# A change to a kernel

A Trainium2 kernel in raw Bass. Each change is traced through the code before it is run; then its result is given, and at the end why.

## The inputs

From the reference program:

~~~python
D_MODEL = 1024
BATCH = 1
SEQ = 256
DEPTH = 2
CHUNK = 64
EPS = 1e-6
CONV_CH = D_MODEL // 2
CONV_WIDTH = 31
GLA_HEADS = 4
GLA_DK = D_MODEL // 16
GLA_DV = D_MODEL // 8
GLA_GATE_RANK = 16
GLA_GATE_TAU = 16.0
FOX_HEADS = 16
FOX_HD = D_MODEL // FOX_HEADS
Q_BLOCK = 128
PEER_HEADS = 8
PEER_NKEYS = 128
PEER_N = PEER_NKEYS * PEER_NKEYS
PEER_QDIM = 256
PEER_TOPK = 16
PEER_TOKEN_BLOCK = 128
EVEN_IN = 2 * CONV_CH + 2 * GLA_HEADS * GLA_DK + 2 * GLA_HEADS * GLA_DV + GLA_GATE_RANK
ODD_IN = 3 * FOX_HEADS * FOX_HD + FOX_HEADS
DEPTH_2 = 1
N_Q_HEADS = 8
N_KV_HEADS = 2
HEAD_DIM = 64
Q_GROUP = N_Q_HEADS // N_KV_HEADS
ATT_WIDTH = N_Q_HEADS * HEAD_DIM
KV_WIDTH = N_KV_HEADS * HEAD_DIM
WINDOW = 128
ATT_BLOCK = 128
SGU_WIDTH = D_MODEL // 2
SGU_GROUPS = 8
SGU_GROUP_DIM = SGU_WIDTH // SGU_GROUPS
SGU_CHUNK = 128
N_BRANCHES = 2
IN_WIDTH = ATT_WIDTH + 2 * KV_WIDTH + 2 * SGU_WIDTH + N_BRANCHES * D_MODEL
D_FF = 256 * ((8 * D_MODEL // 3 + 255) // 256)
def setup_inputs(seed=0):
    out = dict(first_inputs(seed))
    for name, value in second_inputs(seed + 1).items():
        if name != "x":
            out[name + "_2"] = value
    return out
def setup_inputs(seed=0):
    import zlib
    import numpy as np
    out = dict(_drawn_inputs(seed))
    spreads = {}
    factors = {'ev_conv_ln_b': 4.533,
     'ev_gate_b': 2.918,
     'od_q_norm_g': 4.445,
     'od_k_norm_g': 4.658,
     'ffn_norm': 3.79,
     'q_norm_2': 8.0,
     'k_norm_2': 8.0,
     'sinks_2': 115.264,
     'sgu_norm_2': 5.371,
     'conv_b_2': 4.786,
     'b_s_2': 3.157,
     'ffn_norm_2': 2.836}
    for name, (base, spread) in spreads.items():
        noise = np.random.default_rng([zlib.crc32(name.encode()), seed]).standard_normal(out[name].shape)
        drawn = base * np.exp(spread * noise) if base else spread * noise
        out[name] = jnp.asarray(drawn.astype(out[name].dtype))
    for name, factor in factors.items():
        out[name] = (out[name] * factor).astype(out[name].dtype)
    return out
~~~

## The kernel

This version passes the check below. Parts that the changes do not touch are left out, as marked.

~~~python
from contextlib import ExitStack
import numpy as np
import concourse.bass as bass
from concourse import mybir
F32 = mybir.dt.float32
F32R = mybir.dt.float32r
BF16 = mybir.dt.bfloat16
F16 = mybir.dt.float16
I32 = mybir.dt.int32
U16 = mybir.dt.uint16
U32 = mybir.dt.uint32
ALU = mybir.AluOpType
ACT = mybir.ActivationFunctionType
AX = mybir.AxisListType
P = 128
T = 256
# ... lines 17 to 20 left out
OUT_BANKS = (2, 0, 1, 3)
# ... lines 22 to 33 left out
CONV_CH, CONV_W = 512, 31
CC = CONV_CH // P
# ... lines 36 to 51 left out
def build(nc, a, out):
    ctx = ExitStack()
    with ctx:
# ... lines 55 to 58 left out
        bank = [ctx.enter_context(nc.psum_tensor(f"bank{i}", [P, 512], F32)) for i in range(8)]
# ... lines 60 to 67 left out
        ones = one[:, :].to_broadcast([P, P])
# ... lines 69 to 107 left out
        def b3(ap, n):
            return ap.rearrange("p (a b) -> p a b", a=n)
# ... lines 110 to 120 left out
        e_val, e_sig = carve(CC * T), carve(CC * T)
        UW = T + CONV_W - 1
        e_u = carve(CC * UW)
        e_conv, e_xc = carve(CC * T), carve(CC * T)
        tap_products = [sco[:, j * 4 * T:(j + 1) * 4 * T] for j in range(PAIR_SLOTS)]
        tap_sums = big[:, cursor[0] - 2 * CC * T:cursor[0]].rearrange("p (a n) -> p a n", a=2)[:, :, 2 * T:4 * T]
        last_pair = CONV_W // 2
        e_sq2, e_xn = e_sig, e_val
# ... lines 129 to 142 left out
        e_mu = big[:, at_zb:at_zb + 3 * T]
# ... lines 144 to 195 left out
        names = """gains_loaded ev_raw ev_squares ev_turned ev_tokens ev_blank ev_tables_loaded tables_loaded keys_loaded od_tables_loaded sb_tables_loaded stored
# ... lines 197 to 202 left out
            ev_expb ev_expk ev_dif ev_difexp ev_qk_level ev_level ev_level_in ev_kdec ev_kdec_turned ev_kdt
            ev_gate ev_r ev_chunk_sums ev_states ev_o ev_o_out ev_o_sq ev_o_sum ev_o_root ev_y
            ev_x_hi ev_x_lo y_hi y_lo
            conv_input conv_step tap_product tap_added ln_sum ln_centred ln_sq ln_var ln_root ln_normed ev_ya
# ... lines 207 to 214 left out
        POOL, DVE, WHOLE = range(3)
# ... lines 216 to 272 left out
        def _(sp):
# ... lines 274 to 276 left out
            def stream(name, array, count):
                k0, at = starts[name], 0
                def piece(j):
# ... lines 280 to 283 left out
                    if array == "ev_out":
                        half, pair = j // 4, 2 * (j % 4)
                        return a[array][pair:pair + 2, :, half * 512:(half + 1) * 512].rearrange("o p n -> p o n")
# ... lines 287 to 332 left out
        def _(pool):
# ... lines 334 to 346 left out
            step(pool.memset(e_u.rearrange("p (c t) -> p c t", c=CC)[:, :, 0:CONV_W - 1], 0.0))
# ... lines 348 to 359 left out
            def quadruple(layer, m, i=0):
# ... lines 361 to 364 left out
                for rows, at, n in ((e_rows, 0, 2), (g_parts[:, :], 2, PARTS)):
                    for r in range(n):
                        v = rows[:, r * T:(r + 1) * T][:, bass.ds(t0, GROUP_T)].rearrange("p (t o) -> p t o", o=1)
                        last = pool.tensor_copy(dst[:, at + r], v.to_broadcast([P, GROUP_T, QUAD]))
# ... lines 369 to 395 left out
            for layer in range(2):
# ... lines 397 to 409 left out
                if layer == 0:
# ... lines 411 to 418 left out
                    for p in range(PAIRS):
                        pool.wait_ge(g["fox_inv"], p + 1)
                        for first, keys, b in ((0, P, 0), (P, 2 * P, 1)):
                            v = pair_probs(p)[:, :, first:first + keys]
                            of_head = pair_sums(fx_inv, p)[:, b, :].rearrange("p (h o) -> p h o", o=1).to_broadcast([P, 2, keys])
# ... lines 424 to 448 left out
        def _(act):
# ... lines 450 to 471 left out
            def raw_norm(k, each, units):
                def square(j):
                    act.wait_ge(g["x_ready"], 4 * (k - 1) + j + 1)
                    A(sq[:, j * 512:(j + 1) * 512], xT[:, j * 512:(j + 1) * 512], ACT.Square).then_inc(g["norm_squared"], 1)
# ... lines 476 to 582 left out
            def products(first, end):
                for pair in range(first, end):
                    if pair > PAIR_SLOTS:
                        act.wait_ge(g["tap_added"], pair - PAIR_SLOTS)
                    for half in range(2 if pair < last_pair else 1):
                        w = 2 * pair + half
                        for c in (2, 3):
                            factor, u_at = cw[:, w * CC + c:w * CC + c + 1], c * UW + w
                            shifted = e_u[:, u_at:u_at + T]
                            to = slice((c - 2) * T, (c - 1) * T)
# ... lines 593 to 596 left out
                            else:
                                last = A(tap_products[pair % PAIR_SLOTS][:, half * 2 * T:(half + 1) * 2 * T][:, to], shifted, ACT.Copy, scale=factor)
# ... lines 599 to 604 left out
                    A(xgv[:, c, :], xv[:, c, :], ACT.Copy, scale=gains[:, G_EV * KC + c:G_EV * KC + c + 1]).then_inc(g["ev_raw"], 1)
            for j in range(4):
                A(e_y[:, j * 512:(j + 1) * 512], xT[:, j * 512:(j + 1) * 512], ACT.Square).then_inc(g["norm_squared"], 1)
            for j in range(4):
                act.wait_ge(g["ev_raw"], 2 * j + 2)
                A(xh[:, 2 * j:2 * j + 2, :], b3(xg[:, j * 512:(j + 1) * 512], 2), ACT.Copy).then_inc(g["ev_x_hi"], 1)
            act.dma_start(ev_small[:, 0:139], a["ev_small"]).then_inc(g["ev_tables_loaded"], 16)
            act.dma_start(w_gate2[0:RANK, :], a["w_gate2"]).then_inc(g["ev_tables_loaded"], 16)
            act.dma_start(qk_gain[:, :], a["qk_gain"]).then_inc(g["tables_loaded"], 16)
            act.dma_start(sinks[:, :], a["sinks"]).then_inc(g["tables_loaded"], 16)
            highs(EV_SPLIT[0] + 2)
            act.wait_ge(g["consts"], 1)
            act.wait_ge(g["norm_summed"], 1)
            roots([(rr, bank[4][:, 0:T])], D, "norm_log", "norm_root", G_EV)
            highs(EV_SPLIT[1])
            act.wait_ge(g["ev_z_in"], 2)
            A(e_az, e_zb, ACT.Abs).then_inc(g["act_step"], 1)
            act.wait_ge(g["act_step"], 1)
            A(e_az, e_az, ACT.Exp, scale=-1.0).then_inc(g["act_step"], 1)
            act.wait_ge(g["act_step"], 2)
            A(e_ln, e_az, ACT.Ln, bias=1.0).then_inc(g["ev_z_log"], 1)
            def gate(half):
                act.wait_ge(g["units_out"], 3 + 2 * half)
                v = e_sig[:, half * 512:(half + 1) * 512]
                A(v, v, ACT.Sigmoid).then_inc(g["ev_gate"], 1)
            gate(0)
            nc.scalar.preload_act_table(ACT.Exp)
            act.wait_ge(g["ev_decay_part"], 2)
            A(e_eb, e_b, ACT.Exp).then_inc(g["ev_expb"], 1)
            for lv in range(len(LEVELS)):
                act.wait_ge(g["ev_dif"], 2 * lv + 2)
                A(e_dif[lv], e_dif[lv], ACT.Exp).then_inc(g["ev_difexp"], 1)
            act.wait_ge(g["ev_fade"], 1)
            A(e_kd, e_kd, ACT.Exp).then_inc(g["ev_expk"], 1)
            nc.scalar.preload_act_table(ACT.Sigmoid)
            gate(1)
            act.wait_ge(g["ev_tables_loaded"], 32)
            act.wait_ge(g["conv_input"], 2)
            products(0, 7)
            def v_unit(j):
                act.wait_ge(g["pieces_used"], 15 + 2 * j)
                act.wait_ge(g["units_out"], 7 + j)
                act.wait_ge(g["ev_tokens"], 1)
                for b in range(TB):
                    last = A(token_major(e_v, 512, j)[:, b], unit_bank(7 + j)[:, b * T:(b + 1) * T], ACT.Copy,
                             scale=rr_tokens[:, b:b + 1])
                last.then_inc(g["units_out"], 1)
            v_unit(0)
            products(7, 10)
            v_unit(1)
            products(10, 11)
            highs(20)
            products(11, 13)
            highs(21)
            products(13, last_pair + 1)
            act.wait_ge(g["ev_kdec_turned"], 1)
            A(e_kdt, bank[6][:, :], ACT.Copy).then_inc(g["ev_kdt"], 1)
            def r_gate(r):
                act.wait_ge(g["units_out"], 10 + r)
                v = e_r[:, r * 512:(r + 1) * 512]
                A(v, v, ACT.Silu).then_inc(g["ev_r"], 1)
            def output(r):
                v = slice(r * 512, (r + 1) * 512)
                act.wait_ge(g["ev_o"], r + 1)
                A(e_o[:, v], bank[6 + r][:, :], ACT.Copy).then_inc(g["ev_o_out"], 1)
                act.wait_ge(g["ev_o_out"], r + 1)
                A(e_osq[:, v], e_o[:, v], ACT.Square).then_inc(g["ev_o_sq"], 1)
            def y_high(j, ready, value):
                act.wait_ge(g[ready], value)
# ... lines 674 to 694 stand in the diff
            act.wait_ge(g["ev_o_sum"], 2)
            roots([(e_orr[:, r * 512:(r + 1) * 512], bank[4 + r][:, :]) for r in range(2)], DV, "ev_o_log", "ev_o_root", 0)
            highs(25)
            y_high(2, "ev_y", 1)
            y_high(3, "ev_y", 2)
            u[0] = 11
            n[0] = 29
            highs(n[0] + 1)
            def experts(layer):
                raw_norm(1 + 2 * layer, layer == 1, 8)
                for s in range(8):
                    act.wait_ge(g["key_scored"], 8 * layer + s + 1)
                    A(sco[:, s * 512:(s + 1) * 512], bank[4 + s % 4][:, :], ACT.Copy).then_inc(g["scores_out"], 1)
                def gelu(s, i=0):
                    act.wait_ge(g["summed"], i * BODY + (NK * layer + 2 * s + 2))
                    v = big[:, bass.ds(i * BODY * T + s * 512, 512)]
                    A(v, v, ACT.Gelu).then_inc(g["units_out"], 1)
                def second_half(p, i=0):
                    act.wait_ge(g["pieces_used"], i * BODY + (of_u[layer] + p + 1))
                    A(half_at(p), expert_bank(p)[:, T:2 * T],
                      ACT.Copy).then_inc(g["copied"], 1)
                def gelus(first, count):
                    loops = count // UNITS
                    highs(n[0] + 3)
                    if loops:
                        with act.Fori(0, loops) as i:
                            for q in range(UNITS):
                                for j in range(2):
                                    second_half(2 * (first + q) + j, i)
                                    high(n[0] + 2 * q + 3 + j, i)
                                gelu(first + q, i)
                    n[0] += BODY * loops
                    nh[0] += BODY * loops
                    u[0] += count
                    for s in range(first + UNITS * loops, first + count):
                        for j in range(2):
                            second_half(2 * s + j)
                            n[0] += 1
                            highs(n[0] + 3)
                        gelu(s)
                nc.scalar.preload_act_table(ACT.Gelu)
                gelus(0, 28)
                nc.scalar.preload_act_table(ACT.Exp)
                highs(n[0] + 4)
                for tb in range(TB):
                    act.wait_ge(g["gate_shifted"], TB * layer + tb + 1)
                    v = slot3[:, (2 * TB + tb) * P:(2 * TB + tb + 1) * P]
                    A(v, v, ACT.Exp).then_inc(g["gate_exped"], 1)
                nc.scalar.preload_act_table(ACT.Gelu)
                gelus(28, 2)
                gelus(30, 33)
                second_half(NK - 2)
                n[0] += 1
                highs(n[0] + 3)
                act.wait_ge(g["x_freed"], layer + 1)
                act.wait_ge(g["gated"], 64 * layer + 32)
                first_v = n[0] + 1
                def v_chunk(k, i=0):
                    A(xh[:, (first_v + k) % RING, :], big[:, bass.ds(i * BODY * T + k * T, T)], ACT.Copy).then_inc(g["ax_hi"], 1)
                v_chunk(0)
                v_chunk(1)
                second_half(NK - 1)
                n[0] += 1
                u[0] += 1
                highs(n[0] + 3)
                gelu(NK // 2 - 1)
                v_chunk(2)
                for half in range(2):
                    if half:
# ... lines 764 to 876 left out
            def square(s):
                v = slice(s * 512, (s + 1) * 512)
                A(o_sq[:, v], o_qk[:, v], ACT.Square).then_inc(g["od_sq"], 1)
# ... lines 880 to 903 left out
            for s in range(3):
                A(s_sq[:, s * 512:(s + 1) * 512], s_qk[:, s * 512:(s + 1) * 512], ACT.Square).then_inc(g["sb_sq"], 1)
# ... lines 906 to 1020 left out
        def _(dve):
# ... lines 1022 to 1030 left out
            def low_pair(src, j):
                dve.wait_ge(g["x_hi_done"], 4 * xs[0] + j + 1)
                c = slice(2 * j, 2 * j + 2)
# ... lines 1034 to 1067 left out
            def raw_norm(k, first, work):
# ... lines 1069 to 1081 left out
                for kind, at in work:
# ... lines 1083 to 1093 left out
                    else:
                        dve.wait_ge(g["pieces_used"], n[0] + 2 * at + 2)
                        V.tensor_tensor(kind(at), b3(bank[(u[0] + at) % UNITS][:, :], 2),
                                        rr.rearrange("p (o t) -> p o t", o=1).to_broadcast([P, 2, T]),
# ... lines 1098 to 1133 left out
            def scaled(dst, unit, pieces):
                dve.wait_ge(g["pieces_used"], pieces)
                V.tensor_tensor(b3(dst, 2), b3(unit_bank(unit)[:, :], 2),
                                rr.rearrange("p (o t) -> p o t", o=1).to_broadcast([P, 2, T]), ALU.mult).then_inc(g["units_out"], 1)
# ... lines 1138 to 1186 left out
            def difference(lv):
                m = LEVELS[lv]
                lower, upper, b_lower, b_upper = both_halves(lv)[:4]
                ref = b_lower[:, :, m - 1:m].to_broadcast([P, 2 * T // (2 * m), m])
# ... lines 1191 to 1197 left out
            V.tensor_tensor(b3(e_kd, 2 * NCH), b8[:, :, CHUNK - 1:CHUNK].to_broadcast([P, 2 * NCH, CHUNK]), b8,
                            ALU.subtract).then_inc(g["ev_fade"], 1)
            cv, uv = b3(e_conv, CC), e_u.rearrange("p (c t) -> p c t", c=CC)
            def conv_input(half):
                dve.wait_ge(g["ev_gate"], half + 1)
                dve.wait_ge(g["units_out"], 4 if half else 2)
                pair = slice(2 * half, 2 * half + 2)
                V.tensor_tensor(uv[:, pair, CONV_W - 1:UW], b3(e_val, CC)[:, pair], b3(e_sig, CC)[:, pair],
# ... lines 1206 to 1209 left out
            def tap(c, w):
                if w:
                    dve.wait_ge(g["conv_step"], at_step[c])
                    ins = V.scalar_tensor_tensor(cv[:, c, :] if w == CONV_W - 1 else mixed[c], uv[:, c, w:w + T],
                                                 cw[:, w * CC + c:w * CC + c + 1], mixed[c], ALU.mult, ALU.add)
# ... lines 1215 to 1223 left out
            def first_taps(first, end):
                for w in range(first, end):
                    tap(0, w)
                    tap(1, w)
            atv = e_at.rearrange("p (r c t) -> p r c t", r=2, t=P)
            def take(at, lv):
                if at:
                    dve.wait_ge(g["ev_level_in"], 2 * at)
                else:
                    dve.wait_ge(g["ev_blank"], 1)
                    settle()
                for r in range(2):
                    dve.wait_ge(g["ev_level"], at + 1)
                    V.copy_predicated(atv[:, r], e_mask[:, lv * P:(lv + 1) * P].rearrange("p (o t) -> p o t", o=1).to_broadcast([P, 4, P]),
                                      b3(bank[4 + 2 * (at % 2) + r][:, :], 4)).then_inc(g["ev_level_in"], 1)
            def faded(lv):
                lower, upper = both_halves(lv)[:2]
                k_lower, q_upper = both_halves(lv)[4], both_halves(lv)[7]
                dve.wait_ge(g["ev_difexp"], lv + 1)
                V.tensor_tensor(lower, lower, k_lower, ALU.mult).then_inc(g["ev_qk_level"], 1)
                V.tensor_tensor(upper, upper, q_upper, ALU.mult).then_inc(g["ev_qk_level"], 1)
            conv_input(0)
            scaled(e_val[:, 512:1024], 3, 7)
            first_taps(0, 5)
            scaled(e_sig[:, 512:1024], 4, 9)
            first_taps(5, 6)
            conv_input(1)
            first_taps(6, 10)
            dve.wait_ge(g["pieces_used"], 11)
            V.scalar_tensor_tensor(b3(e_q, 2), b3(unit_bank(5)[:, :], 2), DK ** -0.5,
                                   rr.rearrange("p (o t) -> p o t", o=1).to_broadcast([P, 2, T]),
                                   ALU.mult, ALU.mult).then_inc(g["units_out"], 1)
            first_taps(10, 17)
            scaled(e_k, 6, 13)
            dve.wait_ge(g["units_out"], 7)
            for lv in range(6):
                faded(lv)
            dve.wait_ge(g["ev_expk"], 1)
            V.tensor_tensor(e_kd, e_k, e_kd, ALU.mult).then_inc(g["ev_kdec"], 1)
            dve.wait_ge(g["ev_expb"], 1)
            V.tensor_tensor(e_qb, e_q, e_eb, ALU.mult).then_inc(g["ev_kdec"], 1)
            first_taps(17, 18)
            take(0, 6)
            take(1, 0)
            first_taps(18, 26)
            take(2, 1)
            take(3, 2)
            first_taps(26, CONV_W)
            take(4, 3)
            take(5, 4)
            low(starts["ev_in"] + 19)
            low(starts["ev_in"] + 20)
            take(6, 5)
            dve.wait_ge(g["ev_chunk_sums"], 1)
            st = e_state.rearrange("p (c f n) -> p c f n", c=3, f=2)
            step(V.tensor_copy(st[:, 0], bank[7][:, 0:256].rearrange("p (f n) -> p f n", f=2)))
            settle()
            for c, src in ((1, bank[6][:, 0:256]), (2, bank[7][:, 256:512])):
                for f in range(2):
                    e = f * T + c * CHUNK + CHUNK - 1
                    step(V.scalar_tensor_tensor(st[:, c, f], st[:, c - 1, f], e_eb[:, e:e + 1], src[:, f * DV:(f + 1) * DV],
                                                ALU.mult, ALU.add))
                settle()
            V.memset(neg_row[:, 0:1], 0.0).then_inc(g["ev_states"], 1)
            dve.wait_ge(g["units_out"], 9)
            scaled(e_r[:, 0:512], 9, 19)
            scaled(e_r[:, 512:1024], 10, 21)
            dve.wait_ge(g["ln_sum"], 1)
            for c in range(CC):
                V.scalar_tensor_tensor(b3(e_xc, CC)[:, c, :], bank[3][:, 0:T], -1.0 / CONV_CH, cv[:, c, :],
# ... lines 1294 to 1302 stand in the diff
            low(starts["ev_out"] + 2)
            dve.wait_ge(g["ev_o_root"], 2)
            dve.wait_ge(g["ev_o_out"], 2)
            step(V.scalar_tensor_tensor(e_o, e_o, glag, e_orr, ALU.mult, ALU.mult))
            settle()
            for f in range(2):
                dve.wait_ge(g["ev_r"], f + 1)
                dst = e_y[:, (4 + 2 * f) * T:(6 + 2 * f) * T].rearrange("p (r t) -> p r t", r=2)
                gate = e_r[:, 2 * f * T:2 * (f + 1) * T].rearrange("p (r t) -> p r t", r=2)
                V.tensor_tensor(dst, e_o.rearrange("p (r f t) -> p f r t", r=2, f=2)[:, f], gate, ALU.mult).then_inc(g["ev_y"], 1)
            low(starts["ev_out"] + 3)
            for j in (2, 3):
                mixed_low(j)
            low(starts["ev_out"] + 5)
            low(starts["ev_out"] + 6)
            u[0] = 11
            n[0] = 29
            for j in range(4):
                if j == 2:
                    low(n[0] - 1)
                if j == 3:
                    low(n[0])
                    raw_low(G_PEER0, 0)
                dve.wait_ge(g["pieces_used"], n[0] - 3 + j)
                v = xT[:, j * 512:(j + 1) * 512]
                V.tensor_tensor(v, bank[OUT_BANKS[j]][:, :], v, ALU.add).then_inc(g["x_ready"], 1)
            def add_halves(layer, p, i=0):
                dve.wait_ge(g["copied"], i * BODY + (NK * layer + p + 1))
                V.tensor_tensor(big[:, bass.ds(i * BODY * T + p * T, T)], expert_bank(p)[:, 0:T],
                                half_at(p), ALU.add).then_inc(g["summed"], 1)
            def top16(vals, idx, src, groups, width, every, keep_up):
                done = [0]
                def counted(ins):
                    step(ins)
                    done[0] += 1
                    if done[0] % every == 0:
                        keep_up()
                def at(ap, j, half):
                    return ap[:, j * 16 + 8 * half:j * 16 + 8 * half + 8]
                def row(j):
                    return src[:, j * width:(j + 1) * width]
                for half in range(2):
                    for j in range(groups):
                        counted(V.max(at(vals, j, half), row(j)))
                    settle()
                    for j in range(groups):
                        counted(V.max_index(at(idx, j, half), at(vals, j, half), row(j)))
                    if not half:
                        settle()
                        for j in range(groups):
                            counted(V.match_replace(row(j), at(vals, j, 0), row(j), NEG_BIG))
                        settle()
            def experts(layer):
                q_out = lambda s: b3(big[:, s * 512:(s + 1) * 512], 2)
                raw_norm(1 + 2 * layer, 1, [("low", 2), ("low", 3), ("low", 4), ("root", 0), (q_out, 0), ("low", 5), ("h", 0)]
                         + [step_of for s in range(1, 6) for step_of in ((q_out, s), ("low", 2 * s + 4), ("low", 2 * s + 5))]
                         + [(q_out, 6), ("split", 0), ("split", 1), ("split", 2), (q_out, 7), ("split", 3)])
                added = [0]
                def keep_up(to=None):
                    to = added[0] + 1 if to is None else to
                    for p in range(added[0], to):
                        add_halves(layer, p)
                    added[0] = to
                n[0] += 16 + NK
                for tb in range(TB):
                    dve.wait_ge(g["scores_out"], 8 * layer + 4 * (tb + 1))
                    top16(top_v[:, tb * 256:(tb + 1) * 256], top_i[:, tb * 256:(tb + 1) * 256],
                          sco[:, tb * 2048:(tb + 1) * 2048], 16, NK, 8, keep_up)
                settle()
                top_if, rank_f, second_v = bank[4][:, :], bank[5][:, 0:2 * P], bank[5][:, 2 * P:4 * P]
                step(V.tensor_copy(top_if, top_i))
                cand, oh = sco[:, 0:2048], sco[:, 2048:4096]
                for tb in range(TB):
# ... lines 1376 to 1380 left out
                    step(V.tensor_tensor(cand.rearrange("p (h a b) -> p h a b", h=PH, a=16),
                                         tv[:, :, 0, :].rearrange("p h (k o) -> p h k o", o=1).to_broadcast([P, PH, 16, 16]),
                                         tv2[:, :, 1, :].rearrange("p h (o k) -> p h o k", o=1).to_broadcast([P, PH, 16, 16]),
# ... lines 1384 to 1392 left out
                    for c in range(2):
                        settle()
                        step(V.tensor_tensor(oh.rearrange("p (s k) -> p s k", k=16),
                                             rank_f[:, c * P:(c + 1) * P].rearrange("p (s o) -> p s o", o=1).to_broadcast([P, P, 16]),
                                             iota16[:, 0:16].rearrange("p (o k) -> p o k", o=1).to_broadcast([P, P, 16]), ALU.is_equal))
# ... lines 1398 to 1400 left out
                        step(V.tensor_tensor(v, v, ti[:, :, c, :].rearrange("p h (o k) -> p h o k", o=1).to_broadcast([P, PH, 16, 16]), ALU.mult))
# ... lines 1402 to 1408 left out
                    V.tensor_tensor(slot3[:, (2 * TB + tb) * P:(2 * TB + tb + 1) * P].rearrange("p (h k) -> p h k", h=PH),
                                    cvv, cvv[:, :, 0:1].to_broadcast([P, PH, 16]), ALU.subtract).then_inc(g["gate_shifted"], 1)
                keep_up(56)
                for tb in range(TB):
# ... lines 1413 to 1419 left out
                    V.tensor_tensor(gt, gt, gs.rearrange("p (h o) -> p h o", o=1).to_broadcast([P, PH, 16]),
# ... lines 1421 to 1433 left out
                def build(m, i=0):
# ... lines 1435 to 1441 left out
                    def match(dst, first, n, row):
                        keys = iota16[:, first:first + n].rearrange("p (o e q) -> p o e q", o=1, q=QUAD)
                        shape = [P, GROUP_T, n // QUAD, QUAD]
                        return V.tensor_tensor(fours(dst), keys.to_broadcast(shape), of_token[:, row].to_broadcast(shape), ALU.is_equal)
# ... lines 1446 to 1449 left out
                    for p in range(PARTS):
                        gates = of_token[:, 2 + p].to_broadcast([P, GROUP_T, HALF // QUAD, QUAD])
# ... lines 1452 to 1540 left out
            def fox():
                def mask(h):
# ... lines 1543 to 1545 left out
                    for b, cols in enumerate((slice(0, P), slice(P, 3 * P))):
# ... lines 1547 to 1601 left out
            def attention(p, sgu):
# ... lines 1603 to 1615 left out
                def prob(h):
# ... lines 1617 to 1623 left out
                    for first, keys, b in ((0, P, 0), (P, 2 * P, 1)):
                        V.tensor_tensor(PR[:, first:first + keys], PR[:, first:first + keys],
                                        sm[:, 6 + b:7 + b].to_broadcast([P, keys]), ALU.mult).then_inc(g["at_prob"], 1)
# ... lines 1627 to 1653 left out
            def head_norm(first, end):
                for k in range(first, end):
                    v = slice(SUM_ORDER[k] * 512, (SUM_ORDER[k] + 1) * 512)
# ... lines 1657 to 1684 left out
            for k in range(3):
                v = slice(k * 512, (k + 1) * 512)
# ... lines 1687 to 1691 left out
            def sgu():
                dve.wait_ge(g["sgu_mixed"], 1)
                for j in range(2):
                    step(V.tensor_tensor(s_mix[:, j * 512:(j + 1) * 512].rearrange("p (c b t) -> p c b t", c=2, b=TB),
                                         bank[6 + j][:, :].rearrange("p (c b t) -> p c b t", c=2, b=TB),
                                         s_bs[:, j * 256:(j + 1) * 256].rearrange("p (c o t) -> p c o t", c=2, o=1).to_broadcast([P, 2, TB, P]),
# ... lines 1698 to 1812 left out
        def _(pe):
            n, u = [0], [0]
            mm = nc.tensor.matmul
            def keep_warm(count, unused=3):
                for _ in range(count):
                    mm(bank[unused][:, 0:T], zeros[:, :], ident[:, :].bitcast(BF16), start=True, stop=True)
            def raw_units(k, units):
# ... lines 1820 to 1827 left out
                def first_unit():
# ... lines 1829 to 1831 left out
                    rows = [slice(c * P, (c + 1) * P) for c in range(KC)]
# ... lines 1833 to 1885 left out
            def features(dst, w, ready=None):
                hi, lo, low_ready = w
                rows = [slice(c * P, (c + 1) * P) for c in range(KC)]
# ... lines 1889 to 1907 left out
            def released(dst, w, whole=True):
                hi, lo, low_ready = w
                low_ready()
                for c in range(KC):
                    rows = slice(c * P, (c + 1) * P)
# ... lines 1913 to 1918 left out
            def tokens(dst, w, ready=None):
                hi, lo, low_ready = w
                low_ready()
                for b in range(TB):
                    for c in range(KC):
                        rows, t = slice(c * P, (c + 1) * P), slice(b * P, (b + 1) * P)
# ... lines 1925 to 1928 left out
            def token_unit():
                if u[0] >= UNITS:
                    pe.wait_ge(g["units_out"], u[0] - UNITS + 1)
                for j in range(2):
                    hi, lo, low_ready = weights_in_turn(j, 0)
                    for b in range(TB):
                        dst, t = unit_bank(u[0])[:, b * T:(b + 1) * T], slice(b * P, (b + 1) * P)
                        for c in range(4):
                            cols = slice(c * T, (c + 1) * T)
# ... lines 1938 to 1941 left out
                    for b in range(TB):
                        dst, t = unit_bank(u[0])[:, b * T:(b + 1) * T], slice(b * P, (b + 1) * P)
                        for c in range(4):
                            cols = slice(c * T, (c + 1) * T)
# ... lines 1946 to 1969 left out
            def wide(dst, k, i=0, ready=None, freeing=False):
                pe.wait_ge(g["w_hi_done"], i * BODY + highs_up_to(k))
                hi, lo = w_hi[:, k % RING, :], w_lo[:, k % RING, :]
                rows = [slice(c * P, (c + 1) * P) for c in range(KC)]
# ... lines 1974 to 2034 left out
            def accumulate(count, spread=None, final=True, opened=False, peeled=0):
                def piece(at, i=0, final=False, opening=False):
# ... lines 2037 to 2039 left out
                    for j in range(4):
                        dst, t, cols = bank[4 + j][:, :], slice((j // 2) * P, (j // 2 + 1) * P), slice((j % 2) * 512, (j % 2 + 1) * 512)
# ... lines 2042 to 2071 left out
            def accumulate_down():
                def operands(at, bank_at):
                    s = (n[0] + at) % RING
                    dst, t = bank[4 + bank_at][:, :], slice((bank_at // 2) * P, (bank_at // 2 + 1) * P)
                    cols = slice((bank_at % 2) * 512, (bank_at % 2 + 1) * 512)
# ... lines 2077 to 2174 left out
            for _ in range(12):
                mm(bank[7][:, :], zeros[:, :], zeros[:, :].rearrange("p (o t) -> p o t", o=1).to_broadcast([P, 4, P]),
# ... lines 2177 to 2192 left out
            last.then_inc(g["ev_turned"], 1)
            def level(at, lv):
                if lv < 6:
                    pe.wait_ge(g["ev_qk_level"], 2 * (lv + 1))
                    qe, ke = e_dif[lv], e_dif[lv]
                else:
                    pe.wait_ge(g["units_out"], 7)
                    qe, ke = e_q, e_k
                if at >= 2:
                    pe.wait_ge(g["ev_level_in"], 2 * (at - 1))
                for f in range(2):
                    for b in range(TB):
                        for r in range(2):
                            rows = slice(64 * r, 64 * r + 64)
                            cols = slice(f * T + b * P, f * T + b * P + P)
                            last = mm(bank[4 + 2 * (at % 2) + r][:, (f * TB + b) * P:(f * TB + b + 1) * P],
                                      ke[rows, cols], qe[rows, cols], start=True, stop=True)
                last.then_inc(g["ev_level"], 1)
            one_unit(features)
            for _ in range(3):
                whole_unit()
            whole_unit(by_token=True)
            level(0, 6)
            level(1, 0)
            whole_unit(by_token=True)
            level(2, 1)
            level(3, 2)
            def middle_levels():
                level(4, 3)
                level(5, 4)
            whole_unit(between=middle_levels)
            level(6, 5)
            pe.wait_ge(g["ev_kdec"], 2)
            pe.wait_ge(g["ev_level_in"], 12)
            for b in range(TB):
                for f in range(2):
                    last = nc.tensor.transpose(bank[6][:, (b * 2 + f) * P:(b * 2 + f + 1) * P],
                                               e_kd[:, f * T + b * P:f * T + b * P + P], ident[:, :])
            last.then_inc(g["ev_kdec_turned"], 1)
            def r_piece(j):
                pe.wait_ge(g["units_out"], 8)
                features(unit_bank(u[0])[:, j * T:(j + 1) * T], weights_in_turn(0, 0)).then_inc(g["pieces_used"], 1)
                n[0] += 1
            r_piece(0)
            pe.wait_ge(g["ev_kdt"], 1)
            pe.wait_ge(g["units_out"], 9)
            for c, dst in ((0, bank[7][:, 0:256]), (2, bank[7][:, 256:512]), (1, bank[6][:, 0:256])):
                for h in range(GH):
                    rows = slice(64 * (c % 2), 64 * (c % 2) + 64)
                    last = mm(dst[64 * (h % 2):64 * (h % 2) + 64, (h // 2) * DV:(h // 2 + 1) * DV],
                              e_kdt[rows, (c // 2) * 256 + h * DK:(c // 2) * 256 + (h + 1) * DK],
                              e_v[rows, (c // 2) * 512 + h * DV:(c // 2) * 512 + (h + 1) * DV], start=True, stop=True)
            last.then_inc(g["ev_chunk_sums"], 1)
            r_piece(1)
            u[0] += 1
            st = e_state.rearrange("p (c f n) -> p c f n", c=3, f=2)
            atv = e_at.rearrange("p (r f b t) -> p r f b t", r=2, f=2, b=TB)
            def outputs(r):
                rows = slice(64 * r, 64 * r + 64)
                for f in range(2):
                    h = 2 * f + r
                    for b in range(TB):
                        dst = bank[6 + r][:, (f * TB + b) * P:(f * TB + b + 1) * P]
                        last = mm(dst, e_v[:, b * 512 + h * DV:b * 512 + (h + 1) * DV], atv[:, r, f, b, :], start=True, stop=False)
                        for c in (2 * b, 2 * b + 1):
                            if c:
                                last = mm(dst[:, (c % 2) * CHUNK:(c % 2 + 1) * CHUNK], st[rows, c - 1, f, :],
                                          e_qb[rows, f * T + c * CHUNK:f * T + (c + 1) * CHUNK], start=False, stop=(c % 2 == 1))
                last.then_inc(g["ev_o"], 1)
# ... lines 2262 to 2282 stand in the diff
                if j % 4 == 0:
                    pe.wait_ge(slot_loaded[n[0] % RING], 16 * (n[0] // RING + 1))
                    w = ring[:, n[0] % RING, :]
                    for k in range(4):
                        if j == 0:
                            pe.wait_ge(g["ev_ya"], k + 1)
                        if j == 4 and k % 2 == 0:
                            pe.wait_ge(g["ev_y"], k // 2 + 1)
                        for m in range(2):
                            last = mm(dst[:, m * T:(m + 1) * T], w[:, m * 512 + k * P:m * 512 + (k + 1) * P], e_y[:, ks[k] * T:(ks[k] + 1) * T],
# ... lines 2293 to 2300 stand in the diff
                        for pair in (0, 2):
                            for k in (pair, pair + 1):
                                for m in range(2):
                                    part = hi[:, m * 512 + k * P:m * 512 + (k + 1) * P]
                                    mm(dst[:, m * T:(m + 1) * T], part, xh[:, ks[k], :], start=False, stop=False, skip_group_check=True)
                                    mm(dst[:, m * T:(m + 1) * T], part, xl[:, ks[k], :], start=False, stop=False, skip_group_check=True)
                            low_ready()
                            for k in (pair, pair + 1):
                                for m in range(2):
                                    last = mm(dst[:, m * T:(m + 1) * T], lo[:, m * 512 + k * P:m * 512 + (k + 1) * P], xh[:, ks[k], :],
                                              start=False, stop=False, skip_group_check=True)
                            if pair == 0:
                                last.then_inc(g["raw_used"], 1)
                        last.then_inc(g["pieces_used"], 1)
                        n[0] += 1
                        continue
                    for m in range(2):
                        for k in range(4):
                            part = hi[:, m * 512 + k * P:m * 512 + (k + 1) * P]
                            mm(dst[:, m * T:(m + 1) * T], part, xh[:, ks[k], :], start=(half == k == m == 0), stop=False,
                               skip_group_check=True)
                            mm(dst[:, m * T:(m + 1) * T], part, xl[:, ks[k], :], start=False, stop=False, skip_group_check=True)
                    low_ready()
                    for m in range(2):
                        for k in range(4):
                            last = mm(dst[:, m * T:(m + 1) * T], lo[:, m * 512 + k * P:m * 512 + (k + 1) * P], xh[:, ks[k], :],
                                      start=False, stop=False, skip_group_check=True)
                last.then_inc(g["pieces_used"], 1)
                n[0] += 1
            def experts(layer):
                raw_units(1 + 2 * layer, 8)
                pe.wait_ge(g["keys_loaded"], 16 * (layer + 1))
                for s in range(8):
                    if s >= 4:
                        pe.wait_ge(g["scores_out"], 8 * layer + s - 3)
                    else:
                        pe.wait_ge(g["units_out"], u[0] - 6 + 2 * s)
                    for j in range(4):
                        k = (s % 4) * 4 + j
                        last = mm(bank[4 + s % 4][:, j * P:(j + 1) * P], qT[:, k * T + (s // 4) * P:k * T + (s // 4) * P + P],
                                  keysb[:, k * NK:(k + 1) * NK], start=True, stop=True)
                    last.then_inc(g["key_scored"], 1)
                ready = next_split()
                for p in range(6):
                    if p == 4:
                        pe.wait_ge(g["scores_out"], 8 * (layer + 1))
                    expert_piece(layer, p, 0, ready=ready if p == 0 else None)
                    n[0] += 1
                expert_units(layer, 3, 27)
                pe.wait_ge(g["slots_ready"], TB * (layer + 1))
                pe.wait_ge(g["scores_out"], 8 * (layer + 1))
                for c in range(3):
                    for b in range(TB):
                        dst = (bank[4][:, 0:T], bank[4][:, T:2 * T], bank[5][:, 0:T])[c]
                        last = nc.tensor.transpose(dst[:, b * P:(b + 1) * P], slot3[:, (c * TB + b) * P:(c * TB + b + 1) * P],
                                                   ident[:, :])
                last.then_inc(g["slots_turned"], 1)
                expert_units(layer, 30, 2)
                groups = T // GROUP_T
                base = 2 * groups * layer
                def spread(m, banks, i=0):
                    count = base + m
                    pe.wait_ge(g["first_hot"], i * 3 + (count + 1))
                    pe.wait_ge(g["second_hot"], i * 3 + (count + 1))
                    if count >= 3:
                        pe.wait_ge(g["gated"], i * 3 + (count - 2))
                    second, parts = b3(hot2[count % 3], GROUP_T), [b3(x, GROUP_T) for x in hot1[count % 3]]
                    for j in range(GROUP_T):
                        for p in range(PARTS):
# ... lines 2370 to 2400 left out
            def attention(p, gate_unit, beside):
                def score(h):
                    c = p["base"] + h
                    rows = slice(64 * (h % 2), 64 * (h % 2) + 64)
# ... lines 2405 to 2436 left out
            def fox():
# ... lines 2438 to 2470 left out
                def v_piece(q, j, between=None):
# ... lines 2472 to 2475 left out
                    for b in range(TB):
                        if b and between:
                            between()
                        for c in range(4):
                            cols, t = slice(c * T, (c + 1) * T), slice(b * P, (b + 1) * P)
# ... lines 2481 to 2484 left out
                    for b in range(TB):
                        for c in range(4):
                            cols, t = slice(c * T, (c + 1) * T), slice(b * P, (b + 1) * P)
# ... lines 2488 to 2491 left out
                def projected(j, chunks, ready):
# ... lines 2493 to 2495 left out
                    for c in chunks:
                        rows = slice(c * P, (c + 1) * P)
# ... lines 2498 to 2544 left out
            def head_sums(k, s, src, done, mean):
                if k >= 4:
                    pe.wait_ge(g[mean], k - 3)
                for rows in (slice(0, 64), slice(64, 128)):
                    last = mm(bank[4 + k % 4][rows, :], one[rows, :].to_broadcast([64, 64]), src[rows, s * 512:(s + 1) * 512],
# ... lines 2550 to 2598 left out
            def gate_unit(h):
# ... lines 2600 to 2606 left out
                for c in (4, 5, 6, 7, 0, 1, 2, 3):
                    rows = slice(c * P, (c + 1) * P)
# ... lines 2609 to 2616 left out
            def joint(c, chunks, y_ready):
# ... lines 2618 to 2620 left out
                for k in chunks:
                    dst, rows = joint_bank(u[0], c)[:, half * T:(half + 1) * T], slice(k * P, (k + 1) * P)
# ... lines 2623 to 2684 left out
def layout(i):
# ... lines 2686 to 2696 left out
    o["ev_small"] = np.concatenate(
        [np.asarray(i["ev_conv_w"])[0].reshape(CONV_W, CC, P).transpose(2, 0, 1).reshape(P, -1),
# ... lines 2699 to 2728 left out
    both = np.arange(2 * FC).reshape(2, FC).T.reshape(-1)
# ... lines 2730 to 2746 left out
~~~

## The check

Each version is built for the chip and then run in the instruction-level simulator with its race detector on. The run must end, and the outputs must be finite and agree with the reference within bounds. A version can fail by a data race, a semaphore race, a deadlock, NaN or inf, wrong values, a read of memory that it has not written, or a refusal by the build. The simulator fills memory that was never written with NaN and refuses most reads of bytes that still belong to an earlier tile.

## Change 1, to the kernel above

~~~diff
--- before.py
+++ after.py
@@ -674,21 +674,23 @@
                 A(xh[:, 2 * j:2 * j + 2, :], b3(e_y[:, j * 512:(j + 1) * 512], 2), ACT.Copy).then_inc(g["y_hi"], 1)
             r_gate(0)
             nc.scalar.preload_act_table_set("natural_log_exp_and_others")
-            act.wait_ge(g["ln_centred"], 4)
-            A(e_sq2, e_xc, ACT.Square).then_inc(g["ln_sq"], 1)
             output(0)
+            for pair in range(2):
+                v = slice(2 * pair * T, 2 * (pair + 1) * T)
+                act.wait_ge(g["ln_centred"], 2 * pair + 2)
+                A(e_sq2[:, v], e_xc[:, v], ACT.Square).then_inc(g["ln_sq"], 1)
             highs(23)
+            output(1)
             act.wait_ge(g["ln_var"], 1)
             roots([(e_mu[:, 0:T], bank[3][:, T:2 * T])], CONV_CH, "ln_log", "ln_root", 0)
             nc.scalar.preload_act_table(ACT.Silu)
-            act.wait_ge(g["ln_normed"], 1)
             for c in range(CC):
+                act.wait_ge(g["ln_normed"], c + 1)
                 A(e_y[:, c * T:(c + 1) * T], e_xn[:, c * T:(c + 1) * T], ACT.Silu, bias=lnb[:, c:c + 1],
                   scale=lng[:, c:c + 1]).then_inc(g["ev_ya"], 1)
             act.wait_ge(g["pieces_used"], 21)
             y_high(0, "ev_ya", 2)
             y_high(1, "ev_ya", 4)
-            output(1)
             r_gate(1)
             highs(24)
             nc.scalar.preload_act_table_set("natural_log_exp_and_others")
@@ -1294,9 +1296,8 @@
                                        ALU.mult, ALU.add).then_inc(g["ln_centred"], 1)
             dve.wait_ge(g["ln_centred"], 4)
             dve.wait_ge(g["ln_root"], 1)
-            V.tensor_tensor(b3(e_xn, CC), b3(e_xc, CC),
-                            e_mu[:, 0:T].rearrange("p (o t) -> p o t", o=1).to_broadcast([P, CC, T]),
-                            ALU.mult).then_inc(g["ln_normed"], 1)
+            for c in range(CC):
+                V.tensor_tensor(b3(e_xn, CC)[:, c, :], b3(e_xc, CC)[:, c, :], e_mu[:, 0:T], ALU.mult).then_inc(g["ln_normed"], 1)
             low(starts["ev_out"] + 1)
             for j in range(2):
                 mixed_low(j)
@@ -2262,21 +2263,23 @@
             def output_sum(r):
                 pe.wait_ge(g["ev_o_sq"], r + 1)
                 mm(bank[4 + r][:, :], ones, e_osq[:, r * 512:(r + 1) * 512], start=True, stop=True).then_inc(g["ev_o_sum"], 1)
+            pe.wait_ge(g["ev_level_in"], 14)
+            pe.wait_ge(g["ev_states"], 1)
+            outputs(0)
             pe.wait_ge(g["conv_step"], 2 * CONV_W)
             pe.wait_ge(g["tap_added"], last_pair + 1)
             for c in range(CC):
                 last = mm(bank[3][:, 0:T], ones, b3(e_conv, CC)[:, c, :], start=(c == 0), stop=(c == CC - 1))
             last.then_inc(g["ln_sum"], 1)
-            pe.wait_ge(g["ev_level_in"], 14)
-            pe.wait_ge(g["ev_states"], 1)
-            outputs(0)
-            pe.wait_ge(g["ln_sq"], 1)
+            outputs(1)
+            pe.wait_ge(g["ln_sq"], 2)
             for c in range(CC):
                 last = mm(bank[3][:, T:2 * T], ones, b3(e_sq2, CC)[:, c, :], start=(c == 0), stop=(c == CC - 1))
             last.then_inc(g["ln_var"], 1)
-            outputs(1)
             output_sum(0)
+            output_sum(1)
             pe.wait_ge(g["units_out"], 11)
+            keep_warm(8, OUT_BANKS[0])
             for j in range(8):
                 half, dst = j // 4, bank[OUT_BANKS[j % 4]]
                 ks = [4 * half + k for k in range(4)]
@@ -2293,8 +2296,6 @@
                                       start=(half == k == m == 0), stop=False, skip_group_check=True)
                 else:
                     hi, lo, low_ready = weights_in_turn(0, 0)
-                    if j == 1:
-                        output_sum(1)
                     if j % 4 == 1:
                         pe.wait_ge(g["y_lo"], 2 * half + 2)
                     if j == 7:
~~~

### Trace

1. Hunks in diff order.
 - Scalar: `output(0)` moves ahead of the square. The square of `e_xc` into `e_sq2` splits in two, with `ln_sq` incremented twice. `output(1)` (bank 7, `e_o`, `e_osq`) moves ahead of the `ln_var` wait. The `ln_normed` wait becomes `c + 1` inside the loop.
 - Vector: one `tensor_tensor` with `ln_normed` +1 becomes four [P, 256] ones, +4 in all.
 - Tensor: `outputs(0)` (bank 6) goes before the `ln_sum` matmuls (bank 3, columns 0:256). `outputs(1)` (bank 7) goes before `ln_var` (bank 3, columns 256:512), whose wait becomes `ln_sq` 2. Both `output_sum` calls (banks 4, 5) precede the output loop, and `keep_warm(8, OUT_BANKS[0])` writes bank 2. The `output_sum(1)` at j == 1 goes.

2. `ln_sq` and `ln_centred`. Vector increments `ln_centred` once per c, 1 to 4. Scalar pair 0 waits for 2 and squares columns 0:512, which are c = 0, 1. Pair 1 waits for 4 and squares 512:1024, c = 2, 3. Each increments `ln_sq`, so Tensor's `pe.wait_ge(g["ln_sq"], 2)` means all 1024 columns are squared. The counts match.

3. Can Tensor write the upper half of bank 3 while Vector still reads the lower half? The Trainium skill's PSUM page makes that a collision even at disjoint columns. `ln_sq` 2 requires `ln_centred` 4, which is incremented by the last of Vector's four reads of `bank[3][:, 0:T]`. Pair 0's earlier square cannot release Tensor alone, since the wait is 2. No overlap remains.

4. `ln_normed`. Vector writes `e_xn` slice c from `e_xc` slice c and `e_mu[:, 0:T]`, all [128, 256], after `ln_centred` 4 and `ln_root` 1. Scalar at c = 0 waits for 1, at c = 2 for 3, at c = 3 for 4, and reads exactly the slice that increment covers. `e_xn` is `e_val`, last read by `conv_input` earlier on Vector. `e_sq2` is `e_sig`, also read there. Both were consumed before the taps that feed `ln_sum`, hence before `ln_centred`. The operands are SBUF tensors and legal for Vector.

5. Tensor's `outputs(0)` ahead of the convolution sum. Its waits `ev_level_in` 14 and `ev_states` 1 moved with it. Fourteen comes from seven `take` calls of two increments. Banks 4 to 7 have then been read by all takes. Vector's reads of `bank[7][:, 0:256]`, `bank[6][:, 0:256]` and `bank[7][:, 256:512]` are followed by `settle()` and the memset that increments `ev_states`. `e_kdt`'s copy from bank 6 was awaited through `ev_kdt`. `outputs(1)` in bank 7 is covered by the same two waits. The inputs `e_qb`, `e_at`, `e_state` and `e_v` precede them: `ev_kdec` 2 and `units_out` 9 were awaited earlier.

6. Does an early `output(0)` touch live bytes? It formerly ran after `ln_centred` 4 and now may run while Vector or Pool works on `e_conv`. Its destinations `e_o` and `e_osq` are assigned in lines left out, so an alias with `e_conv` cannot be decided there. The printed carves show `e_val`, `e_sig`, `e_u`, `e_conv`, `e_xc`, with `tap_sums` laid over the second halves of the last two. No printed line puts `e_o` or `e_osq` on them. This stays a residual risk, not a fault.

7. Deadlock trace over the new order.
 - Vector reaches `ev_states` 1, then `scaled(e_r..., 9, 19)` and `scaled(..., 10, 21)`, whose pieces come from Tensor before this section. `units_out` reaches 11. It then waits for `ln_sum`.
 - Tensor runs `outputs(0)`, then waits for `conv_step` 62 and `tap_added` 16. Scalar issued every product, up to `last_pair + 1`, before this block, so Pool can finish. `ln_sum` and `outputs(1)` follow with no further wait.
 - Scalar takes `ev_o` 1, then `ln_centred` 2 and 4, `highs(23)`, then `ev_o` 2, already issued by Tensor.
 - Tensor gets `ln_sq` 2 and issues `ln_var`. Scalar computes the root, Vector normalises, Scalar fills `ev_ya`.

 No edge turns back.

8. `output_sum(0)` and `output_sum(1)` wait for `ev_o_sq` 1 and 2. Scalar's `output(1)` stands before its `ln_var` wait, and `output_sum(1)` is after `ln_var` on Tensor, so each side can advance. Destinations are banks 4 and 5, whose last readers were the seventh take, counted by `ev_level_in` 14. The reader `roots` waits for `ev_o_sum` 2, now reached sooner. `ev_o_sum` still totals 2.

9. `highs(23)` keeps its place ahead of the `ln_var` wait. `pieces_used` stands at 21 there in both orders, because the 22nd piece is in the loop after `ln_var`. Whatever ring condition its omitted body carries sees the same reachable count.

10. `keep_warm(8, 2)`. Could bank 2 hold an unread unit? The body of `unit_bank` is left out, but the preceding `units_out` 11 counts all eleven units, 0 to 10, as evacuated, by Scalar and Vector alike. The old loop also wrote bank 2 after the same wait. The destination [128, 256] matches the moving operand, `ident` in 2-byte elements. The groups close with `stop=True`.

11. Does that leave stale bits? Eight warm matmuls set `has_written` on columns 0:256. The first real one for j = 0 has `start=(half == k == m == 0)` true, and the skill's PSUM page says it clears the whole 2 KiB bank. Then m = 1 at columns 256:512 overwrites and k = 1 to 3 accumulate. The warm values do not survive.

12. Bank 3 is rewritten at j = 3. Scalar's root reads `bank[3][:, T:2 * T]`. Tensor at j = 0 already waited for `ev_ya` 4, which follows `ln_normed`, which follows `ln_root`. That read is closed.

13. Scalar functions: `output(1)` uses Copy and Square under the log/exp set. Its inner wait `ev_o_out` r + 1 still reads 1 then 2, in call order. The skill's ScalarE page lists cheap functions such as copy as filler in every set, and the back end loads tables where needed. Values do not change.

14. Weighing: each split counter matches its waits, the bank orders are closed, and no cycle appears. The riskiest new access is Tensor's `ln_var` write into bank 3 beside Vector's reads, closed by `pe.wait_ge(g["ln_sq"], 2)`. The unseen placement of `e_o` and `e_osq` is the remaining doubt. The forecast is a pass.

Verdict before the run: it passes the check (chance of passing: 83 in 100).

### Result

The version passed the check. It also gave the right result on a Trainium2 chip.

## Why change 1 passed

A near version failed with a data race:

~~~text
PsumBankConflict: PSUM bank conflict (core 0): PE WRITE(bank3) and the earlier DVE READ(bank3) both use PSUM bank 3, partitions 0-31, and nothing orders them: the earlier instruction is DVE instruction #171 and engine PE is only synchronized with DVE instructions through #169.
[cut]
~~~

From that version to this one:

~~~diff
--- before.py
+++ after.py
@@ -2273,7 +2273,6 @@
             last.then_inc(g["ln_sum"], 1)
             outputs(1)
+            pe.wait_ge(g["ln_sq"], 2)
             for c in range(CC):
-                if c % 2 == 0:
-                    pe.wait_ge(g["ln_sq"], c // 2 + 1)
                 last = mm(bank[3][:, T:2 * T], ones, b3(e_sq2, CC)[:, c, :], start=(c == 0), stop=(c == CC - 1))
             last.then_inc(g["ln_var"], 1)
~~~

The place that could most easily break is Tensor's `ln_var` sum into `bank[3][:, T:2 * T]`, beside Vector's centring, which reads `bank[3][:, 0:T]` four times. The columns are disjoint but the bank is the same. The Trainium skill's PSUM page states that two engines on one bank and quadrant at once collide even at disjoint columns, and the message applies the checker's rule for the same bank.

Splitting the square makes `ln_sq` 1 mean only `ln_centred` 2: two of the four Vector reads are done. The line `pe.wait_ge(g["ln_sq"], 2)` ahead of the loop closes the gap. The second square waits for `ln_centred` 4, so all four reads are complete before Tensor's first write.

The near version waited inside the loop with `pe.wait_ge(g["ln_sq"], c // 2 + 1)`, so at c = 0 it needed only 1. Its data dependency was met, since c = 0 and 1 of `e_sq2` were ready, but nothing ordered its write after Vector's last two reads of the bank. Its message has Tensor ordered through DVE #169 and a read by #171. Those are likely the centring instructions for c = 1 and c = 3, two apart, as `ln_centred` 2 and 4 are.

The trace in hindsight. The forecast was right. Step 3 decided it: it tied `ln_sq` 2 to `ln_centred` 4 and to the fourth read of bank 3, and step 14 named that access as the riskiest.

Step 4 is false in "Both were consumed before the taps that feed `ln_sum`": `first_taps(0, 5)` and `first_taps(5, 6)` run before `conv_input(1)`, so taps w = 0 to 5 of channels 0 and 1 precede it. The last taps still follow it on Vector, so the reuse of `e_val` and `e_sig` stands.

Step 6 rested on left-out lines for the placement of `e_o` and `e_osq`. Steps 9 and 10 leaned on the omitted bodies of `highs` and `unit_bank`. The simulator pass reports no race from these, and the chip run gave the right result.

To carry over. When a wait on a producer is split so that a PSUM writer can start on the first part, check every engine still reading that bank, in other columns too, and not only whether the writer's input is ready.
